# A change to a kernel

A Trainium2 kernel in Tile. Each change is traced through the code before it is run; then its result is given, and at the end why.

## The inputs

From the reference program:

~~~python
D_MODEL = 1024
BATCH = 1
SEQ = 256
DEPTH = 2
CHUNK = 64
N_A_LAYERS = DEPTH // 2
N_B_LAYERS = DEPTH - N_A_LAYERS
A_HEADS = 8
A_KEY_DIM = 128
A_VAL_DIM = D_MODEL // A_HEADS
A_FORGET_DIM = A_HEADS * A_KEY_DIM
A_IN_DIM = 2 * A_FORGET_DIM + 2 * D_MODEL
B_HEADS = 16
B_HEAD_DIM = D_MODEL // B_HEADS
B_DIM = B_HEADS * B_HEAD_DIM
B_PAST_CHUNKS = 8
B_BAND = (B_PAST_CHUNKS + 1) * CHUNK
REL_CLIP = 256
N_REL = REL_CLIP + CHUNK
FFN_DIM = -(-8 * D_MODEL // (3 * 256)) * 256
NORM_EPS = 1e-6
N_MOD = 6
MASK_VALUE = -1e30
MIN_FORGET = 1e-30
DEPTH_2 = 1
N_MIXERS = 4
N_HEADS = 16
GROUP_HEADS = N_HEADS // N_MIXERS
HEAD_DIM = D_MODEL // N_HEADS
GROUP_WIDTH = GROUP_HEADS * HEAD_DIM
MOBA_BLOCK = 256
MOBA_TOPK = 3
NSA_KV_HEADS = 1
NSA_CMP_LEN = 32
NSA_CMP_STRIDE = 16
NSA_CMP_HIDDEN = 2 * HEAD_DIM
NSA_SEL_BLOCK = 64
NSA_SEL_TOPN = 16
NSA_WINDOW = 512
DIFF_QK_DIM = HEAD_DIM // 2
SWA_KV_HEADS = 2
SWA_WINDOW = 128
D_FF = 4 * D_MODEL
CONV_WIDTH = 3
Q_BLOCK = 128
def setup_inputs(seed=0):
    out = dict(first_inputs(seed))
    for name, value in second_inputs(seed + 1).items():
        if name != "x":
            out[name + "_2"] = value
    return out
def setup_inputs(seed=0):
    import zlib
    import numpy as np
    out = dict(_drawn_inputs(seed))
    spreads = {}
    factors = {'norm_mix': 6.692,
     'norm_ffn': 4.598,
     'a_out_norm': 8.0,
     'kv_norm': 8.0,
     'kv_mod_b': 3.176,
     'attn_post_norm_2': 3.529,
     'ffn_pre_norm_2': 3.439,
     'ffn_post_norm_2': 52.672,
     'nsa_cmp_pos_k_2': 54.129,
     'nsa_cmp_b1_k_2': 200.0,
     'nsa_cmp_b1_v_2': 50.388,
     'diff_lambda_q1_2': 6.335,
     'diff_lambda_k1_2': 3.244,
     'diff_lambda_q2_2': 6.954,
     'diff_lambda_k2_2': 4.731,
     'diff_subln_2': 4.637,
     'swa_sinks_2': 117.296,
     'ffn_conv_b_2': 24.36,
     'nsa_cmp_w1_k_2': 3.253,
     'nsa_cmp_w2_k_2': 3.364,
     'nsa_cmp_pos_v_2': 6.331}
    for name, (base, spread) in spreads.items():
        noise = np.random.default_rng([zlib.crc32(name.encode()), seed]).standard_normal(out[name].shape)
        drawn = base * np.exp(spread * noise) if base else spread * noise
        out[name] = jnp.asarray(drawn.astype(out[name].dtype))
    for name, factor in factors.items():
        out[name] = (out[name] * factor).astype(out[name].dtype)
    return out
~~~

## The kernel

This version passes the check below. Parts that the changes do not touch are left out, as marked.

~~~python
import math
from contextlib import ExitStack
import numpy as np
import concourse.bass as bass
import concourse.tile as tile
from concourse import mybir
from concourse._compat import with_exitstack
F32 = mybir.dt.float32
F32R = mybir.dt.float32r
I32 = mybir.dt.int32
AF = mybir.ActivationFunctionType
OP = mybir.AluOpType
AX = mybir.AxisListType
P = 128
D = 1024
KT = 8
S = 256
# ... lines 18 to 20 left out
MASKED = -1e30
LEVELS = (64, 32, 16, 8, 4, 2, 1)
# ... lines 23 to 26 left out
RAW_BUFS = 7
WT_BUFS = 4
AHEAD = 2
UNIT = 1088
B2_ORDER = """
u50 sca u60 u51 u52 nq0 u53 ab:0 cx nq1 h0 h1 sc:0 col ex:0 u61 h2 h3 dq0 c0 fi:0 sc:1 c1 dq1 ex:1 c2 ab:2
fi:1 c3 dk0 tr:0 sc:2 ex:2 c4 dk1 sc:3 fi:2 c5 dv0 ab:4 tr:1 pv:0 dv1 pv:1 c6 ex:3 sq0 sc:4 tr:2 ne0 fi:3 ab:5
sq1 ex:4 sk0 ey:4 tr:3 ab:6 sc:5 fi:4 sk1 pv:2 pv:3 mi:4 ab:7 ex:5 mq0 ey:5 tr:4 fi:5 r0 sc:6 mq1 ex:6 fi:6
mi:5 sc:7 pv:4 mk0 mk1 ab:8 tr:5 ne1 no:4 ex:7 mv0 fi:7 pv:5 sc:8 tr:6 mv1 tr:7 no:5 r1 ab:9 ex:8 fi:8 P0 pv:6
sc:9 r3 P1 pv:7 tr:8 P2 ex:9 fi:9 P3 pv:8 tr:9 P4 P5 pv:9 r2 P6
"""
L1_ORDER = """
u0 v0 v1 y20 u1 u2 y21 u3 y22 v2 u4 ka0 u5 kb0 u6 u7 q2 u8 u9 ka1 qa0 y30 kb1 qb0 qa1 sc0 qb1 sc1 y31 y32 z2
ex0 ex1 ka2 fi0 sc2 v3 fi1 tr0 y33 y34 sc3 ex2 kb2 tr1 y35 fi2 y36 qa2 qb2 pv0 qa3 sc4 y37 qb3 sc5 ka3 ex4 q3
y40 y41 ex3 v4 pv1 y42 fi3 kb3 v5 ex5 tr2 sc6 fi4 tr3 pv2 fi5 ex6 sc7 tr4 y43 pv3 fi6 ex7 y44 fi7 v6 y45 v7
# ... lines 42 to 55 stand in the diff
    t = np.arange(P)[None, :]
    ident = np.eye(P, dtype=np.float32)
# ... lines 58 to 72 stand in the diff
        pair.append((si // (2 * h) == ti // (2 * h)) & (si % (2 * h) < h) & (ti % (2 * h) >= h))
    pair.append(si == ti)
    pair = np.concatenate(pair, 1).astype(np.int32)
    q = np.arange(P)[:, None]
    k = np.arange(S)[None, :]
    dist0 = q - k[:, :P]
    dist1 = q + P - k
    dist = np.concatenate([dist0, dist1], 1).astype(np.float32)
    causal = np.where(dist >= 0, dist, -MASKED).astype(np.float32)
    window = np.where((dist >= 0) & (dist < 128), dist, -MASKED).astype(np.float32)
    slopes = _slopes(1)
    end = np.arange(15) * 16 + 31
    tok = np.arange(2)[None, :, None] * P + np.arange(P)[:, None, None]
    ok = (end[None, None, :] <= tok)
    cb = np.zeros((P, 2, 2, 2, 15), np.float32)
    for e in range(2):
        for p in range(2):
            b = (-slopes[2 * p + e] * (tok - end).astype(np.float32)).astype(np.float32)
            cb[:, e, p] = np.where(ok, b, MASKED)
# ... lines 92 to 98 stand in the diff
class Unit:
    def __init__(self, k, w, pieces, raw=False):
        self.k, self.w, self.pieces, self.raw_only = k, w, pieces, raw
        self.raw = self.hi = self.lo = None
class Step:
    def __init__(self, fn, units=(), cost=1.0):
        self.fn, self.units, self.cost, self.before = fn, list(units), cost, None
def weave(main, side, start=0.0, end=1.0):
    if not side:
        return list(main)
# ... lines 109 to 120 left out
@with_exitstack
def kernel_body(ctx: ExitStack, tc: tile.TileContext, x, c, mod_w, mod_b, norm_mix, norm_ffn,
                      ffn_w_in, ffn_w_out, a_w_in, a_w_out, a_lb, a_out_norm, kv_norm, kv_mod_w,
                      kv_mod_b, kv_w, b_w_q, b_w_o, b_rel_bias, final_norm, attn_pre_norm_2,
                      attn_post_norm_2, ffn_pre_norm_2, ffn_post_norm_2, w_in_2, w_out_2,
                      nsa_cmp_pos_k_2, nsa_cmp_w1_k_2, nsa_cmp_b1_k_2, nsa_cmp_w2_k_2,
# ... lines 127 to 133 stand in the diff
    big = ctx.enter_context(tc.tile_pool(name="big", bufs=1))
    wts = ctx.enter_context(tc.tile_pool(name="wts", bufs=1))
    wk = ctx.enter_context(tc.tile_pool(name="wk", bufs=2))
    phase = {}
    ps = ctx.enter_context(tc.tile_pool(name="ps", bufs=1, space=bass.MemoryType.PSUM))
    ctx.enter_context(tc.manual_schedule())
    def slot(i, dt=F32, w=2048):
        return big.tile([P, w], dt, name=f"s{i}", tag=f"s{i}", bufs=1)
    def bank(tag="b", bufs=3):
        return ps.tile([P, 512], F32, name="pb_" + tag, tag=tag, bufs=bufs)
    def acc_bank():
        return bank("acc", 4)
# ... lines 146 to 150 left out
    def ph(w, name, bufs=2, dt=F32, tag=None):
        return phase["p"].tile([P, w], dt, name=name, tag=tag or name, bufs=bufs)
    def small(w, name, bufs=2, dt=F32):
        return wk.tile([P, w], dt, name=name, tag=name, bufs=bufs)
# ... lines 155 to 157 left out
    state = {"pos": 0, "dma": 0, "conv": 0, "conv_w": 0, "used_w": 0, "look": -1, "late": None}
    consumed = []
    def emit_dma(u):
        u.raw = wts.tile([P, UNIT], F32, name="w_raw", tag="w_raw", bufs=RAW_BUFS)[:, :u.k * u.w]
        u.raw = u.raw.rearrange("p (k w) -> p k w", k=u.k)
        for c0, w, ap, *pr in u.pieces:
            p0, p1 = pr or (0, P)
            SY.dma_start(u.raw[p0:p1, :, c0:c0 + w], ap)
    def emit_conv(u):
        n = u.k * u.w
        hi = wts.tile([P, UNIT], F32R, name="w_hi", tag="w_hi", bufs=WT_BUFS)[:, :n]
        lo = wts.tile([P, UNIT], F32R, name="w_lo", tag="w_lo", bufs=WT_BUFS)[:, :n]
        raw = u.raw.rearrange("p k w -> p (k w)")
        SC.copy(hi, raw)
        if state["late"] is None:
            DV.tensor_sub(lo, raw, hi.bitcast(F32))
        else:
            state["late"].append((lo, raw, hi.bitcast(F32)))
        u.hi = hi.rearrange("p (k w) -> p k w", k=u.k)
        u.lo = lo.rearrange("p (k w) -> p k w", k=u.k)
# ... lines 178 to 200 left out
        for st in steps:
# ... lines 202 to 204 left out
        for st in steps:
# ... lines 206 to 218 left out
    def unit_A(w, r0, c0, k=4, width=256):
# ... lines 220 to 228 left out
        PE.matmul(o, lhsT=whi, rhs=xhi, start=start, stop=False, skip_group_check=True)
        PE.matmul(o, lhsT=whi, rhs=xlo, start=False, stop=False, skip_group_check=True)
        PE.matmul(o, lhsT=wlo, rhs=xhi, start=False, stop=stop, skip_group_check=True)
    def lin_A(w, c0, act, evac, alloc=bank):
        box = {}
        def half(i, u):
            if i == 0:
                box["p"] = alloc()
            p = box["p"]
            xhi, xlo = act()
            for k in range(4):
                for m in range(2):
                    mm3(p[:, 256 * m:256 * m + 256], u.hi[:, k, P * m:P * m + P], u.lo[:, k, P * m:P * m + P],
                        xhi[:, 4 * i + k], xlo[:, 4 * i + k], i == 0 and k == 0 and m == 0, i == 1 and k == 3)
            if i == 1:
                evac(p)
        return [Step(lambda u: half(0, u), [unit_A(w, 0, c0)], 2.6),
                Step(lambda u: half(1, u), [unit_A(w, 512, c0)], 2.6)]
# ... lines 247 to 264 left out
    def out_proj(w, ks, operand, evac, nlast=2):
        box = {}
        def first(i, u):
            if i == 0:
                box["a"] = [acc_bank() for _ in range(4)]
            hi, lo = operand(ks[i])
            acc_pairs(box["a"], u, hi, lo, range(4), i == 0, False)
        n0 = len(ks) - nlast
        def last(*us):
            for j in range(4):
                for i, u in enumerate(us, n0):
                    hi, lo = operand(ks[i])
                    acc_pairs(box["a"], u, hi, lo, [j], False, i == len(ks) - 1)
                evac(j, box["a"][j])
        st = [Step(lambda u, i=i: first(i, u), [unit_row(w, P * ks[i])], 2.6) for i in range(n0)]
        st.append(Step(last, [unit_row(w, P * k) for k in ks[n0:]], 2.6 * nlast))
        return st
    early = cst.tile([P, 256], F32, name="early")
    ident, mean_d = early[:, 0:128], early[:, 128:256]
# ... lines 284 to 328 left out
    def vcol(n):
        o, r, _ = VB[n]
# ... lines 331 to 361 left out
        GP.dma_start(sinks_b, bass.AP(tensor=swa_sinks_2.tensor, offset=swa_sinks_2.offset, ap=[[0, P], [1, 4]]))
# ... lines 363 to 366 left out
        DV.tensor_scalar(ca, ca, 1.0, None, op0=OP.add)
# ... lines 368 to 370 left out
    def square(src, w=512):
        sq = small(512, "sq", 3)
        SC.activation(sq[:, :w], src, AF.Square)
        return sq
    def x_sum(b):
        sq = small(512, "sq", 3)
# ... lines 377 to 381 left out
        SC.activation(m, m, AF.Ln, bias=epsc, scale=1.0 / D)
        SC.activation(m, m, AF.Exp, scale=-0.5)
# ... lines 384 to 400 left out
    def stat_mm(st, sq, j, n=4):
# ... lines 402 to 404 left out
    def rstd_of(st, w=256, name="rstd", bufs=2):
        r = small(512, name, bufs)[:, :w]
        SC.activation(r, st, AF.Ln, bias=epsc, scale=1.0)
        SC.activation(r, r, AF.Exp, scale=-0.5)
# ... lines 409 to 428 left out
        DV.tensor_scalar(sinks_8, sinks_b, 8.0, None, op0=OP.mult)
# ... lines 430 to 436 left out
    def gemv(w, c0, dst, bias, on_pe=KT, tags=("ga", "ga")):
# ... lines 438 to 463 left out
        st = [Step(lambda u, k=k: acc(k, u), [unit_gemv(w, P * k, c0)], 0.5) for k in range(KT)]
# ... lines 465 to 468 left out
    def gemv_w(*a):
# ... lines 470 to 472 left out
    def gemv_mod(layer, i, gemv=gemv):
        return gemv(mod_w[layer], D * i, modT[layer][:, 8 * i:8 * i + 8], modb[layer][:, 8 * i:8 * i + 8])
# ... lines 475 to 477 left out
        DV.scalar_tensor_tensor(dst, sc, 1.0, gain, op0=OP.add, op1=OP.mult)
    ubox = {}
    def apply(*args):
        for _ in apply_parts(*args):
            pass
    def apply_parts(tag, slots, A, B, rstd, lag=0, k0=0, k1=KT):
# ... lines 484 to 487 left out
        hi, lo = ubox[tag]
# ... lines 489 to 508 left out
    def act(tag):
        return lambda: ubox[tag]
# ... lines 511 to 531 left out
    def residual(gate, stat, tables=False):
        def evac(j, p):
            for m in range(2):
                k = 2 * j + m
                DV.scalar_tensor_tensor(hT()[:, k], p[:, 256 * m:256 * m + 256], gate()[:, k:k + 1], hT()[:, k],
                                        op0=OP.mult, op1=OP.add)
            sq = square(hT()[:, 2 * j:2 * j + 2].rearrange("p k t -> p (k t)"))
# ... lines 539 to 542 left out
            stat[j] = sq
# ... lines 544 to 546 left out
    st0 = {}
# ... lines 548 to 550 left out
    def gemv_tile(k, i):
        c0 = P * (2 * i + k % 2)
        def acc(u):
            if i and k % 2 == 0:
                gbox["g"] = bank("gv", 1)
            for n in range(KT):
                j = n % 4
                PE.matmul(gbox["g"][32 * j:32 * j + 32, c0:c0 + P], lhsT=crep[:, n, :], rhs=u.raw[:, n, :],
                          start=n < 4, stop=n >= 4, tile_position=(0, 32 * j))
        ap = mod_w[0][:, D * i + P * k:D * i + P * k + P].rearrange("(k p) m -> p k m", p=P)
        return Step(acc, [Unit(KT, P, [(0, P, ap)], raw=True)], 0.6)
    def gemv_copy(i0=0, i1=2):
        if i1 == 2:
            gbox["s"] = small(512, "sig", 2)
        SC.copy(gbox["s"][:, 256 * i0:256 * i1], gbox["g"][:, 256 * i0:256 * i1])
    def gemv_sum(h, i0=0, i1=2):
        p = bank("gv", 1) if i1 - i0 == 2 else bank()
        for n in range(2 * i0, 2 * i1):
            PE.transpose(p[:, P * n:P * n + P], gbox["s"][:, P * n:P * n + P], ident)
        r = small(4, "gsum", 2)
        DV.tensor_reduce(r[:, 2 * i0:2 * i1], p.rearrange("p (n j r) -> p n j r", n=4, j=4)[:, 2 * i0:2 * i1, :, 0],
                         axis=AX.X, op=OP.add)
# ... lines 573 to 577 left out
    def u0_part(h, look):
        for i, _ in enumerate(apply_parts("u0", (1, 2), cols[:, 0:8], mod(0, 0), st0["r"], 0, 2 * h, 2 * h + 2)):
            if i == 0 and state["late"]:
                DV.tensor_sub(*state["late"].pop())
                state["late"] = None
        state["look"] = look
    xp = [Step(lambda j=j: x_prep(j)) for j in range(4)] + [Step(x_stat)]
    xs = [Step(lambda b=b: x_sum(b)) for b in range(2)]
    gq = [[gemv_tile(2 * h + e, i) for i in (1, 0) for e in range(2)] + [Step(gemv_copy), Step(lambda h=h: gemv_sum(h))]
          for h in range(4)]
    def first_conv():
        state["look"], state["late"] = 0, []
    steps += [Step(start_c)] + xs + xp[:2] + gq[0][:2] + [Step(vec_prep)]
    steps += [Step(lambda: gemv_copy(1, 2)), Step(lambda: gemv_sum(0, 1, 2))] + gq[0][2:3] + xp[4:]
    steps += gq[0][3:4] + [Step(lambda: gemv_copy(0, 1)), Step(lambda: gemv_sum(0, 0, 1))] + [Step(first_conv)]
    tab = {}
    LATE = 3 * P + 2 * 384 + 120 + 30 + 15
    late = cst.tile([P, LATE], F32, name="late")
    mean_h, mean_64 = late[:, 0:128], late[:, 128:256]
    causal, window = late[:, 256:640], late[:, 640:1024]
    cmp_bias, cmp_ok, flip = late[:, 1024:1144], late[:, 1144:1174], late[:, 1174:1302]
    pick15 = late[:, 1302:1317]
    one_lb, lb = cols[:, 8:16], cols[:, 16:24]
    def start_u():
# ... lines 602 to 612 stand in the diff
        z = small(KT, "lbz", 1)
        DV.tensor_sub(z, a, a)
        SC.activation(z, z, AF.Exp)
        r = small(KT, "lbr", 1)
        DV.reciprocal(r, z)
        DV.tensor_mul(z, z, r)
# ... lines 619 to 626 stand in the diff
        T["q"] = slot(3).rearrange("p (k t) -> p k t", k=KT)
        T["sg"] = slot(5).rearrange("p (k t) -> p k t", k=KT)
        T["k"] = slot(4).rearrange("p (k t) -> p k t", k=KT)
        T["f"] = slot(7).rearrange("p (k t) -> p k t", k=KT)
        v = slot(6)
        T["v"] = [v[:, 0:D], v[:, D:2 * D]]
    steps.append(Step(start_hgrn))
    qf, qf_evac, g_steps = [], [], []
    for j in range(4):
        def ev_q(p, j=j):
            SC.activation(T["q"][:, 2 * j:2 * j + 2].rearrange("p k t -> p (k t)"), p, AF.Silu)
        qf_evac.append(ev_q)
    def gates_of(sg, j):
        for m in range(2):
            h = 2 * j + m
            s_ = sg[:, 256 * m:256 * m + 256]
            DV.tensor_scalar(T["f"][:, h], s_, one_lb[:, h:h + 1], lb[:, h:h + 1], op0=OP.mult, op1=OP.add)
            DV.tensor_scalar(T["k"][:, h], s_, cols[:, 24 + h:25 + h], one_lb[:, h:h + 1], op0=OP.mult, op1=OP.add)
    def pair(n, j):
        return T[n][:, 2 * j:2 * j + 2].rearrange("p k t -> p (k t)")
    def sig_a(t):
        DV.tensor_scalar(t, t, 2.0 ** 60, None, op0=OP.min)
    def sig_b(t):
        SC.activation(t, t, AF.Ln, bias=ones[:, 0:1], scale=1.0)
        SC.activation(t, t, AF.Exp, scale=-1.0)
    for j in range(2):
        def ev_f(p, j=j):
            sg = small(512, "sig", 2)
            SC.activation(sg, p, AF.Sigmoid)
            gates_of(sg, j)
        qf_evac.append(ev_f)
    items = {}
# ... lines 659 to 665 stand in the diff
    for j in range(4):
        def ev_g(p, j=j):
# ... lines 668 to 674 stand in the diff
    G = {}
    first = {}
    def lin_first(h, a, u):
        xhi, xlo = ubox["u0"]
        if h == 0 and a == 0:
            for n in range(2):
                first[n] = acc_bank()
            for w, x_, k in ((u.hi, xhi, 0), (u.hi, xhi, 1), (u.hi, xlo, 0), (u.hi, xlo, 1), (u.lo, xhi, 0), (u.lo, xhi, 1)):
                for n in range(2):
                    for m in range(2):
                        c0 = 256 * n + P * m
                        PE.matmul(first[n][:, 256 * m:256 * m + 256], lhsT=w[:, k, c0:c0 + P], rhs=x_[:, k],
                                  start=m == 0 and k == 0 and w is u.hi and x_ is xhi, stop=False, skip_group_check=True)
            return
        for n in (2 * a, 2 * a + 1):
            if h == 0:
                first[n] = acc_bank() if n < 4 else bank()
            for k in range(2):
                for m in range(2):
                    c0 = 256 * (n % 2) + P * m
                    mm3(first[n][:, 256 * m:256 * m + 256], u.hi[:, k, c0:c0 + P], u.lo[:, k, c0:c0 + P],
# ... lines 696 to 698 left out
    lf = [[Step(lambda u, h=h, a=a: lin_first(h, a, u), [unit_A(wa, 256 * h, (0, 512, 1024)[a], 2, 512)], 2.6)
           for a in range(3)] for h in range(4)]
    for h in range(4):
        steps += [Step(lambda h=h: u0_part(h, LOOK if h == 3 else 1))] + [Step(start_w)] * (h == 3) + lf[h][:1]
        if h < 3:
# ... lines 704 to 706 left out
            if h == 2:
                steps += [Step(start_t)]
        else:
            steps += lf[h][1:]
    v_steps = []
    for j in range(2):
        def ev_v(pp, j=j):
# ... lines 714 to 772 stand in the diff
            else:
                AB[p] = AB[p - 2]
# ... lines 775 to 820 stand in the diff
    def hg_pv(p):
        b = acc_bank() if p < 3 else bank("gv", 1)
        OP_[p] = b
        for h in range(2):
            vs = [T["v"][i][:, P * (2 * p + h):P * (2 * p + h) + P] for i in range(2)]
            PE.matmul(b[:, 256 * h:256 * h + P], lhsT=vs[0], rhs=AB[p][:, 256 * h:256 * h + P], start=True, stop=True)
            PE.matmul(b[:, 256 * h + P:256 * h + 256], lhsT=vs[0], rhs=A1[p][:, P * h:P * h + P], start=h == 0,
                      stop=False, skip_group_check=True)
            PE.matmul(b[:, 256 * h + P:256 * h + 256], lhsT=vs[1], rhs=AB[p][:, 256 * h + P:256 * h + 256],
                      start=False, stop=True, skip_group_check=True)
    def hg_sq(p):
        OP_[p, "sq"] = square(OP_[p])
    def hg_st(p):
        st = acc_bank() if p < 3 else bank()
        PE.matmul(st, lhsT=mean_h, rhs=OP_[p, "sq"], start=True, stop=True)
        OP_[p, "st"] = st
    def hg_r(p):
        OP_[p, "r"] = rstd_of(OP_[p, "st"], 512)
    def hg_n(p):
        o = T["f"][:, 2 * p:2 * p + 2].rearrange("p k t -> p (k t)")
        DV.scalar_tensor_tensor(o, OP_[p], vcol("a_out_norm"), OP_[p, "r"], op0=OP.mult, op1=OP.mult)
        DV.tensor_mul(o, o, T["sg"][:, 2 * p:2 * p + 2].rearrange("p k t -> p (k t)"))
    def hg_o(p):
        if p == 0:
            T["ohi"] = slot(1, F32R).rearrange("p (k t) -> p k t", k=KT)
            T["olo"] = slot(2, F32R).rearrange("p (k t) -> p k t", k=KT)
        o = T["f"][:, 2 * p:2 * p + 2].rearrange("p k t -> p (k t)")
        hi = T["ohi"][:, 2 * p:2 * p + 2].rearrange("p k t -> p (k t)")
        lo = T["olo"][:, 2 * p:2 * p + 2].rearrange("p k t -> p (k t)")
        SC.copy(hi, o)
        OP_[p, "o"] = lo, o, hi
    def hg_ol(p):
        lo, o, hi = OP_[p, "o"]
        DV.tensor_sub(lo, o, hi.bitcast(F32))
    def ordered(items, order, name):
        order = order.split()
        assert sorted(order) == sorted(items), set(order) ^ set(items)
        return [s for key in order for s in items[key]]
    def S_(f, *a, cost=1.0):
# ... lines 860 to 876 stand in the diff
    stA = {}
    aproj = out_proj(a_w_out[0], list(range(KT)), lambda k: (T["ohi"][:, k], T["olo"][:, k]),
                     residual(lambda: mod(0, 2), stA))
# ... lines 880 to 886 stand in the diff
            items[f"q{i}"] = g[8:-1]
# ... lines 888 to 894 stand in the diff
        def first():
            if layer == 0:
                open_phase("mid")
                A_["flip"] = ph(P, "flip", 1, F32R)
                DV.tensor_copy(A_["flip"], flip)
            a_col(A, nffn[layer], mod(layer, 4))
        return first, lambda: apply(tag, slots, A, mod(layer, 3), stat["r"])
    def ffn(w_gate, c_gate, w_up, c_up, w_out, rounds, u, gated, hidden, down, down_last, mid=None):
        HB = {}
        gu = []
        for r in range(rounds):
# ... lines 906 to 909 left out
            gate, up = lin_A(w_gate, c_gate + 256 * r, u, ev_gate), lin_A(w_up, c_up + 256 * r, u, ev_up)
            if mid:
                up[0].before = lambda r=r: mid(HB[r])
            gu.append(gate + up)
        box = {}
        def dn(r, i, un):
            if r == 0 and i == 0:
                box["a"] = [acc_bank() for _ in range(4)]
# ... lines 918 to 921 left out
        st = list(gu[0])
        for r in range(1, rounds):
            st += gu[r]
            for i in range(2):
                st.append(Step(lambda un, r=r, i=i: dn(r - 1, i, un), [unit_row(w_out, 256 * (r - 1) + P * i)], 2.6))
        st.append(Step(dn_last, [unit_row(w_out, 256 * (rounds - 1) + P * i) for i in range(2)], 5.2))
        return st
    def split_hidden(r, hid):
        h = slot(5 + 2 * (r % 2), F32R)
        hi, lo = h[:, 0:512], h[:, 512:D]
        SC.copy(hi, hid)
        DV.tensor_sub(lo, hid, hi.bitcast(F32))
        return (hi.rearrange("p (m t) -> p m t", m=2), lo.rearrange("p (m t) -> p m t", m=2))
    def swi_gate(r, g):
        sg = small(512, "sig", 2)
# ... lines 937 to 960 left out
    def bias_turn(i, u):
        if i == 0:
            A_["bias"] = ph(4096, "bias", 1).rearrange("p (h c) -> p h c", h=16)
            GP.memset(A_["bias"][0:64, :, 192:256], MASKED)
        n = P if i < 3 else 64
        for s in range(2):
# ... lines 967 to 970 left out
            c0 = 64 * i + 32 * s
            SC.copy(A_["bias"][P - n:P, :, c0:c0 + 32], b[P - n:P].rearrange("p (c h) -> p h c", h=16))
# ... lines 973 to 1016 left out
        for blk, (cs, bias) in enumerate(((slice(0, P), b0), (slice(P, 384), b1))):
            DV.tensor_tensor_reduce(t[:, i, cs], bs[i][:, cs], bias, op0=OP.add, op1=OP.max, scale=1.0, scalar=init,
                                    accum_out=mx[:, 2 * blk + i:2 * blk + i + 1])
    def softmax_max(mx, scale, sinks=None):
# ... lines 1021 to 1058 left out
    def pv(o, pt, v0, v1, start, stop):
        PE.matmul(o, lhsT=v0, rhs=pt[:, 0:S], start=start, stop=False, skip_group_check=True)
# ... lines 1061 to 1095 left out
    items = {}
# ... lines 1097 to 1124 left out
    def final_residual(j, p):
# ... lines 1126 to 1131 left out
        hi, lo = ubox["b2"]
# ... lines 1133 to 1141 left out
        sq = square(hT()[:, 2 * j:2 * j + 2].rearrange("p k t -> p (k t)"))
        sf = ph(768, "att", 4)[:, 0:512]
        for k in ks:
            SC.activation(sf[:, 256 * (k % 2):256 * (k % 2) + 256], hT()[:, k], AF.Square,
                          scale=vcol("final_norm")[:, k:k + 1])
# ... lines 1147 to 1162 left out
    def b2_scale():
        stat_lag(4, [stD, stE])
        open_phase("b2")
        r1 = rstd_of(stD["p"][:, 0:256])
# ... lines 1167 to 1169 left out
        r2 = rstd_of(t)
# ... lines 1171 to 1248 left out
    def ev_u6(p):
# ... lines 1250 to 1252 left out
        gv = g.rearrange("p (b w) -> p b w", b=2)
        SC.activation(gv, B_["v6"][:, :, 128:140], AF.Exp, scale=-1.0)
        DV.tensor_scalar(g, g, 1.0, None, op0=OP.add)
# ... lines 1256 to 1273 left out
    def add_alibi(bs, key, scale, sinks=None, sinks8=None):
# ... lines 1275 to 1297 left out
    def m_pv(p):
        o = bank()
        for e in range(2):
            c0 = 64 * (2 * p + e)
# ... lines 1302 to 1319 left out
        DV.tensor_scalar(rb, rb, neg_lam, None, op0=OP.mult)
# ... lines 1321 to 1329 left out
    def d_pv(p):
        o = bank("gv", 1) if p else acc_bank()
        for e in range(2):
            c0 = 64 * (2 * p + e)
# ... lines 1334 to 1338 left out
        st = bank()
# ... lines 1340 to 1354 left out
    def c_hid(j, u):
        for l in range(8):
            g = l % 4
            for e in range(2):
                PE.matmul(B_["hid"][e][32 * g:32 * g + 32, 0:P], lhsT=B_["xp"][64 * e:64 * e + 64, 8 * j + l, :],
                          rhs=u.raw[64 * e:64 * e + 64, l, :], start=j == 0 and l < 4, stop=j == 3 and l >= 4,
                          tile_position=(64 * e, 32 * g), skip_group_check=True)
# ... lines 1362 to 1383 left out
        DV.tensor_scalar(z, z, 0.044715, 1.0, op0=OP.mult, op1=OP.add)
# ... lines 1385 to 1390 left out
        DV.tensor_scalar(z, z, 1.0, None, op0=OP.add)
# ... lines 1392 to 1416 left out
        DV.tensor_reduce(m8, s8, axis=AX.X, op=OP.max)
# ... lines 1418 to 1422 left out
        DV.tensor_reduce(r8, s8, axis=AX.X, op=OP.add)
# ... lines 1424 to 1447 left out
    def n_fin(it):
# ... lines 1449 to 1451 left out
        r2 = r.rearrange("p (b i) -> p b i", b=2)
# ... lines 1453 to 1455 left out
    def n_pv(it):
# ... lines 1457 to 1460 left out
        c0 = 0 if j == 1 else 64
# ... lines 1462 to 1478 left out
    def s_pv(p):
        o = bank("gv", 1)
        for e in range(2):
            c0 = 140 + 64 * p
# ... lines 1483 to 1494 left out
    def f2_evac(j, p):
        B_["y", j] = p
        sq = square(p)
# ... lines 1498 to 1503 left out
    def f2_start():
        st = bank()
# ... lines 1506 to 1508 left out
        hi = slot(1, F32R).rearrange("p (k t) -> p k t", k=KT)
        lo = slot(2, F32R).rearrange("p (k t) -> p k t", k=KT)
        ubox["f2"] = (hi, lo)
        pre = vcol("ffn_pre")
# ... lines 1513 to 1526 left out
        st = bank()
# ... lines 1528 to 1551 left out
    def down_B(acc, un, hi, lo, start, tbs=(0, 1), stop=False):
# ... lines 1553 to 1556 left out
    def down_B_last(acc, us, h):
        exp_tables()
        grow = [B_["grow"][:, 512 * i:512 * i + 512] for i in range(2)]
        for b in range(2):
            a = acc[2 * b:2 * b + 2]
            ss, o = small(4, "ss", 2), [ph(512, "ot", 4) for _ in range(2)]
            for i in range(2):
# ... lines 1564 to 1566 left out
                sq = small(512, "sq", 3)
                SC.activation(sq, a[i], AF.Square, accum_out=ss[:, i:i + 1])
                if i == 0:
                    DV.tensor_mul(o[0], a[0], grow[0])
            m = small(1, "ms", 2)
            DV.tensor_add(m, ss[:, 0:1], ss[:, 1:2])
            DV.tensor_mul(o[1], a[1], grow[1])
            SC.activation(m, m, AF.Ln, bias=epsc, scale=1.0 / D)
            SC.activation(m, m, AF.Exp, scale=-0.5)
            for i in range(2):
                DV.scalar_tensor_tensor(o[i], o[i], m, B_["xtok"][b][:, 512 * i:512 * i + 512], op0=OP.mult, op1=OP.add)
                SY.dma_start(out[0, P * b:P * b + P, 512 * i:512 * i + 512], o[i])
    def x_tok_step(b, j):
        if j == 0:
            B_.setdefault("xtok", []).append(slot(3 + b)[:, 0:D])
        p = bank("gv", 1)
        for i in range(4):
            PE.transpose(p[:, P * i:P * i + P], hT()[:, 4 * j + i, P * b:P * b + P], ident)
        SC.copy(B_["xtok"][b][:, 512 * j:512 * j + 512], p)
    def grow_load():
        B_["grow"] = ph(D, "grow", 1)
        GP.dma_start(B_["grow"], bass.AP(tensor=ffn_post_norm_2.tensor, offset=ffn_post_norm_2.offset,
# ... lines 1589 to 1591 left out
    fs = {"sc": {"m": m_sc, "d": d_sc, "n": n_sc, "s": s_sc}, "ex": {"m": m_ex, "d": d_ex, "n": n_ex, "s": s_ex},
          "fi": {"m": lambda p: ms_fin("m", p), "d": d_fin, "n": n_fin, "s": lambda p: ms_fin("s", p)},
          "pv": {"m": m_pv, "d": d_pv, "n": n_pv, "s": s_pv}, "ey": {"d": d_ex2}, "mi": {"d": d_mix},
          "no": {"d": d_norm}}
    items = {"sca": [Step(b2_scale)], "col": [Step(b2_cols)], "cx": [S_(c_x)]}
    for key, st in (("u5", p_u5), ("nq", p_nq), ("u6", p_u6), ("dq", p_dq), ("dk", p_dk), ("dv", p_dv), ("sq", p_sq),
                    ("sk", p_sk), ("mq", p_mq), ("mk", p_mk), ("mv", p_mv), ("P", proj[:7])):
        for n, s in enumerate(st):
            items[f"{key}{n}"] = [s]
    for i, it in enumerate(mixers):
        kind, p = it
        for key, by in fs.items():
# ... lines 1604 to 1606 left out
        if kind != "n" or p[1] == 2:
            items[f"ab:{i}"] = [S_(ab_step, it)]
    for n in range(4):
        items[f"h{n}"] = [Step(lambda u, n=n: c_hid(n, u), [unit_w1(n)], 0.6)]
        items[f"r{n}"] = [S_(b2_res, n)]
    for n, f in enumerate((c_copy, c_sum, c_act, c_act2, c_kv, c_sc, c_tr)):
# ... lines 1613 to 1615 left out
    steps += [Step(b2_start)] + ordered(items, B2_ORDER, "b2") + proj[7:]
    steps.append(Step(f2_start))
    f2 = ffn(ffn_w_gate_2[0], 0, ffn_w_up_2[0], 0, ffn_w_down_2[0], 16, act("f2"), conv_gate, mul_hidden, down_B, down_B_last, conv_gelu)
    steps += weave(f2, [S_(grow_load)] + [S_(x_tok_step, b, j) for b in range(2) for j in range(2)], 0.1, 0.7)
# ... lines 1620 to 1623 left out
_INS = ["x", "c", "mod_w", "mod_b", "norm_mix", "norm_ffn", "ffn_w_in", "ffn_w_out", "a_w_in", "a_w_out",
# ... lines 1625 to 1627 left out
        "nsa_cmp_pos_v_2", "nsa_cmp_w1_v_2", "nsa_cmp_b1_v_2", "nsa_cmp_w2_v_2", "diff_lambda_q1_2",
        "diff_lambda_k1_2", "diff_lambda_q2_2", "diff_lambda_k2_2", "diff_subln_2", "swa_sinks_2",
        "ffn_w_gate_2", "ffn_w_up_2", "ffn_conv_w_2", "ffn_conv_b_2", "ffn_w_down_2"]
def kernel(**inputs):
    import concourse.bacc as _bacc
    from concourse.bass_utils import run_bass_kernel_spmd
# ... lines 1634 to 1640 stand in the diff
        aps.append(nc.dram_tensor(name, a.shape, mybir.dt.from_np(a.dtype), kind="ExternalInput").ap())
    out = nc.dram_tensor("out_0_dram", (1, S, D), F32, kind="ExternalOutput").ap()
    with tile.TileContext(nc) as tc:
        kernel_body(tc, *aps, out)
    r = run_bass_kernel_spmd(nc, [arrays], core_ids=[0])
    return r.results[0]["out_0_dram"]
~~~

## The check

Each version is built for the chip and then run in the instruction-level simulator with its race detector on. The run must end, and the outputs must be finite and agree with the reference within bounds. A version can fail by a data race, a semaphore race, a deadlock, NaN or inf, wrong values, a read of memory that it has not written, or a refusal by the build. The simulator fills memory that was never written with NaN and refuses most reads of bytes that still belong to an earlier tile. Tile gives a tile its slot at its first write; tiles of one tag take their slots in the order in which the code first writes them, while other ready work may be reordered; a deadlock over slots is found when the kernel is built.

## Change 1, to the kernel above

~~~diff
--- before.py
+++ after.py
@@ -42,14 +42,12 @@
 tr5 o0 y46 y47 pv4 tr6 o1 o2 z3 q4 pv5 pv6 tr7 o3 pv7 z4 o4 o5
 """
 HG_ORDER = """
-la0 v0 lb0 lc0 v1 v2 h t0 tl0 v3 v4 e05 v5 e04 e02 e07 v6 e00 y20 v7 e06 la1 e03 e01 lb1 x07 x00 x06 f2 x04
-s00 lc1 x03 t1 m00 x05 x02 x01 c00 fa2 m01 m02 c01 s01 tl1 e17 c02 s02 y21 e11 e12 y22 e10 pv0 e13 fb2 sq0 e14
-y23 fc2 w0 y30 x12 q2 st0 e16 f3 e15 wa0 wb0 fa3 la2 x16 x10 wc0 x14 fb3 lb2 r0 y31 x13 x11 n0 w1 x15 x17 s10
-m10 y32 c10 s11 lc2 y40 y33 m12 wa1 s12 m11 fc3 w2 c11 la3 wa2 wb1 t2 c12 tl2 wc1 w3 e23 e27 e25 e24 y41 wa3
-pv1 e26 sq1 e22 x27 e20 x26 e21 lb3 st1 x20 z3 r1 s20 wb2 lc3 x22 m22 t3 x21 n1 x25 o0 x23 tl3 x24 m21 y42 m20
-c21 s22 z2 s21 o1 e36 e37 c20 e31 c22 ol0 e32 e33 pv2 y43 e30 e35 x30 q4 ol1 sq2 x32 x31 wc2 e34 x33 s30 st2
-r2 n2 x37 x34 x35 s32 a0 x36 wb3 a1 wc3 m30 s31 c30 m31 c31 m32 c32 z4 a2 pv3 o2 sq3 a3 st3 r3 ol2 n3 a4 o3 a5
-ol3
+d0 d1 s08 f20 s07 u06 s18 f21 s17 u16 s06 u05 c00 y20 f30 fa2 s16 u15 c10 s05 u04 f31 fb2 s15 u14 s04 u03 c01
+y21 v0 fc2 fa3 s14 u13 c11 s03 u02 d2 v1 fb3 s13 u12 s02 u01 c02 y22 v2 fc3 s12 u11 c12 s01 u00 d3 v3 s11 u10
+s00 y23 w00 pv0 sq0 s10 s28 q2 w01 pv1 sq1 s27 u26 st0 z2 v4 r0 wa0 s38 s26 u25 c20 y30 v5 wb0 st1 s37 u36 s25
+u24 v6 wc0 r1 n0 s36 u35 c30 s24 u23 c21 y31 v7 o0 s35 u34 s23 u22 w10 ol0 s34 u33 c31 s22 u21 c22 y32 w11 s33
+u32 s21 u20 wa1 w20 wb1 s32 u31 c32 s20 y33 w21 wc1 n1 pv2 sq2 s31 u30 z3 w30 o1 wa2 s30 st2 y40 w31 ol1 wb2 r2
+pv3 sq3 wc2 wa3 n2 y41 a0 st3 wb3 o2 y42 a1 wc3 r3 ol2 n3 y43 a2 o3 ol3 z4 a3 a4 a5
 """
 def _tables():
     s = np.arange(P)[:, None]
@@ -58,15 +56,6 @@
     mean_d = np.full((P, P), 1.0 / D, np.float32)
     mean_h = np.full((P, P), 1.0 / P, np.float32)
     mean_64 = np.where(s // 64 == t // 64, 1.0 / 64, 0.0).astype(np.float32)
-    def level(h):
-        r = (t // (2 * h)) * 2 * h + h - 1
-        up = t > r
-        return np.where(up, (s > r) & (s <= t), (s > t) & (s <= r)).astype(np.float32)
-    lv = {h: level(h) for h in LEVELS}
-    suf = (s > t).astype(np.float32)
-    pre = (s <= t).astype(np.float32)
-    span = [suf, lv[64], lv[32], lv[16], lv[8], lv[4], lv[2], lv[1], pre, lv[64], lv[32], lv[16]]
-    span = np.concatenate(span, 1)
     si, ti = s % 32, t[:, :32]
     pair = []
     for h in LEVELS[2:]:
@@ -92,7 +81,7 @@
     early = np.concatenate([ident, mean_d], 1)
     late = np.concatenate([mean_h, mean_64, causal, window, cb.reshape(P, -1),
                            ok.astype(np.float32).reshape(P, -1), ident[::-1], np.tile(np.eye(32, dtype=np.float32)[:, :15], (4, 1))], 1)
-    return early, span, pair, late
+    return early, pair, late
 def _slopes(mixer):
     sl = np.power(np.float32(2.0), np.arange(1, 17, dtype=np.float32) * np.float32(-8.0 / 16))
     return sl[mixer::4].astype(np.float32)
@@ -127,7 +116,7 @@
                       nsa_cmp_pos_v_2, nsa_cmp_w1_v_2, nsa_cmp_b1_v_2, nsa_cmp_w2_v_2,
                       diff_lambda_q1_2, diff_lambda_k1_2, diff_lambda_q2_2, diff_lambda_k2_2,
                       diff_subln_2, swa_sinks_2, ffn_w_gate_2, ffn_w_up_2, ffn_conv_w_2,
-                      ffn_conv_b_2, ffn_w_down_2, t_early, t_span, t_pair, t_late, out):
+                      ffn_conv_b_2, ffn_w_down_2, t_early, t_pair, t_late, out):
     nc = tc.nc
     PE, DV, SC, GP, SY = nc.tensor, nc.vector, nc.scalar, nc.gpsimd, nc.sync
     cst = ctx.enter_context(tc.tile_pool(name="cst", bufs=1))
@@ -602,11 +591,8 @@
         load_vectors()
     def start_t():
         open_phase("hg")
-        tab["m"] = ph(12 * P, "mtab", 1, F32R)
         tab["p"] = ph(6 * 32, "pairm", 1, I32)
         SY.dma_start(tab["p"], t_pair)
-        tab["raw"] = ph(4096, "x", 1)[:, 0:12 * P]
-        SY.dma_start(tab["raw"], t_span)
     def start_w():
         vec_prep2()
         a = vcol("a_lb")
@@ -619,8 +605,6 @@
         DV.tensor_sub(lb, z, z)
         DV.tensor_scalar(one_lb, lb, -1.0, 1.0, op0=OP.mult, op1=OP.add)
         DV.tensor_scalar(cols[:, 24:32], one_lb, -1.0, None, op0=OP.mult)
-    def hg_load():
-        DV.tensor_copy(tab["m"], tab["raw"])
     T = {}
     wa = a_w_in[0]
     def start_hgrn():
@@ -659,7 +643,8 @@
     for j in range(2, 4):
         def ev_f2(p, j=j):
             SC.activation(pair("k", j), p, AF.Exp, scale=-1.0)
-        items[f"f{j}"] = lin_A(wa, 1024 + 256 * j, act("u0"), ev_f2, acc_bank)
+        for n, st in enumerate(lin_A(wa, 1024 + 256 * j, act("u0"), ev_f2, acc_bank)):
+            items[f"f{j}{n}"] = [st]
         items[f"fa{j}"] = [Step(lambda j=j: sig_a(pair("k", j)))]
         items[f"fb{j}"] = [Step(lambda j=j: sig_b(pair("k", j)))]
         items[f"fc{j}"] = [Step(lambda j=j: gates_of(pair("k", j), j))]
@@ -668,7 +653,8 @@
             G[j] = small(512, "sq", 3)
             SC.activation(G[j], p, AF.Exp, scale=-1.0)
             DV.tensor_copy(pair("sg", j), p)
-        items[f"w{j}"] = lin_A(wa, 3072 + 256 * j, act("u0"), ev_g, acc_bank)
+        for n, st in enumerate(lin_A(wa, 3072 + 256 * j, act("u0"), ev_g, acc_bank)):
+            items[f"w{j}{n}"] = [st]
         items[f"wa{j}"] = [Step(lambda j=j: sig_a(G[j]))]
         items[f"wb{j}"] = [Step(lambda j=j: sig_b(G[j]))]
         items[f"wc{j}"] = [Step(lambda j=j: DV.tensor_mul(pair("sg", j), pair("sg", j), G[j]))]
@@ -714,59 +700,38 @@
             for b in range(2):
                 SC.copy(T["v"][b][:, 512 * j:512 * j + 512], pp[b])
         v_steps += lin_B(wa, 2048 + 512 * j, act("u0"), ev_v)
-    LF, X, AB, A1, CB, OP_ = {}, {}, {}, {}, {}, {}
-    def hg_la(p):
-        f, l2 = pair("f", p), small(512, "sig", 2)
-        DV.tensor_scalar(l2, f, 1e-30, 2.0 ** -60, op0=OP.max, op1=OP.min)
-        DV.tensor_scalar(f, f, 2.0 ** -60, None, op0=OP.max)
-        LF[p] = f, l2
-    def hg_lb(p):
-        f, l2 = LF[p]
-        SC.activation(l2, l2, AF.Ln, scale=2.0 ** 60)
-        SC.activation(f, f, AF.Ln)
-    def hg_lc(p):
-        f, l2 = LF[p]
-        DV.tensor_add(f, f, l2)
-        LF[p] = f
-    def hg_t(p):
-        b = bank()
-        for i in range(2):
-            for h in range(2):
-                PE.transpose(b[:, 256 * i + P * h:256 * i + P * h + P],
-                             LF[p][:, 256 * h + P * i:256 * h + P * i + P], ident)
-        hi = ph(512, "lfh", 2, F32R)
-        lo = ph(512, "lfl", 2, F32R)
-        SC.copy(hi, b)
-        LF[p] = (hi, lo, b)
-    def hg_tl(p):
-        hi, lo, b = LF[p]
-        DV.tensor_sub(lo, b, hi.bitcast(F32))
-    def hg_e(p, h, i, s):
-        if p not in X:
-            X[p] = ph(4096, "x", 1).rearrange("p (h l b t) -> p h l b t", h=2, l=8, b=2)
-        hi, lo, _ = LF[p]
-        b = bank()
-        c0 = 512 * s + (1024 if i == 1 and s == 0 else 0)
-        o = 256 * i + P * h
-        PE.matmul(b, lhsT=hi[:, o:o + P], rhs=tab["m"][:, c0:c0 + 512], start=True, stop=False)
-        PE.matmul(b, lhsT=lo[:, o:o + P], rhs=tab["m"][:, c0:c0 + 512], start=False, stop=True)
-        SC.activation(X[p][:, h, 4 * s:4 * s + 4, i, :], b.rearrange("p (l t) -> p l t", l=4), AF.Exp)
-    def hg_g(p, l):
-        q2 = T["q"][:, 2 * p:2 * p + 2]
-        k2 = T["k"][:, 2 * p:2 * p + 2]
+    AB, A1, CB, OP_ = {}, {}, {}, {}
+    DP, QP, SB = {}, {}, {}
+    def hg_d(p):
+        f = pair("f", p)
+        GP.tensor_scalar(f, f, 1e-30, 1.0, op0=OP.max, op1=OP.mult)
+        QP[p] = ph(512, "qp", 4)
+        GP.tensor_mul(QP[p], pair("q", p), f)
+        DP[p] = {1: f}
+        d, o = ph(504, "dp", 2), 0
+        for h in (2, 4, 8, 16, 32, 64):
+            two = DP[p][h // 2].rearrange("p (n s) -> p n s", s=2)
+            DP[p][h] = d[:, o:o + 512 // h]
+            GP.tensor_mul(DP[p][h], two[:, :, 0], two[:, :, 1])
+            o += 512 // h
+    def hg_u(p, l):
+        h = LEVELS[l]
+        d = DP[p][h]
+        k, q = pair("k", p), QP[p]
         if l == 0:
-            DV.tensor_mul(X[p][:, :, 0, 0, :], X[p][:, :, 0, 0, :], k2[:, :, 0:P])
-            DV.tensor_mul(X[p][:, :, 0, 1, :], X[p][:, :, 0, 1, :], q2[:, :, P:S])
+            d, k, q = (t.rearrange("p (h t) -> p h t", h=2) for t in (d, k, q))
+            GP.tensor_mul(k[:, :, 0:64], k[:, :, 0:64], d[:, :, 1:2].to_broadcast([P, 2, 64]))
+            DV.tensor_mul(q[:, :, 192:256], q[:, :, 192:256], d[:, :, 2:3].to_broadcast([P, 2, 64]))
             return
-        hs = LEVELS[l - 1]
-        e = X[p][:, :, l].rearrange("p h b t -> p h (b t)").rearrange("p h (n s t) -> p h n s t", s=2, t=hs)
-        kv = k2.rearrange("p h (n s t) -> p h n s t", s=2, t=hs)
-        qv = q2.rearrange("p h (n s t) -> p h n s t", s=2, t=hs)
-        DV.tensor_mul(e[:, :, :, 0, :], e[:, :, :, 0, :], kv[:, :, :, 0, :])
-        DV.tensor_mul(e[:, :, :, 1, :], e[:, :, :, 1, :], qv[:, :, :, 1, :])
-    def hg_s(p, ls):
-        b = acc_bank() if p < 3 else bank()
-        if ls == (0,):
+        n = 256 // h
+        d = d.rearrange("p (n s) -> p n s", s=2)
+        k, q = (t.rearrange("p (n s t) -> p n s t", s=2, t=h) for t in (k, q))
+        GP.tensor_mul(k[:, :, 0], k[:, :, 0], d[:, :, 1:2].to_broadcast([P, n, h]))
+        DV.tensor_mul(q[:, :, 1], q[:, :, 1], d[:, :, 0:1].to_broadcast([P, n, h]))
+    def hg_s(p, l):
+        k = pair("k", p)
+        q = pair("q", p) if l == 8 else QP[p]
+        if l == 8:
             if p < 2:
                 AB[p] = ph(512, f"ab{p}", 1)
                 GP.memset(AB[p], 0.0)
@@ -775,46 +740,45 @@
             A1[p] = ph(256, "a1", 2)
             CB[p] = ph(P, "cb", 2)
             GP.memset(CB[p], 0.0)
+        if l > 2:
+            if l % 2 == 0:
+                SB[p] = acc_bank() if p < 3 else bank()
+            b = SB[p]
+            for a in range(4):
+                for j in range(0, P, 32):
+                    o = P * (l % 2) + 32 * a
+                    PE.matmul(b[j:j + 32, o:o + 32], lhsT=k[:, P * a + j:P * a + j + 32],
+                              rhs=q[:, P * a + j:P * a + j + 32], start=True, stop=True, tile_position=(0, j))
+            return
+        b = acc_bank() if p < 3 else bank()
+        if l == 0:
             for h in range(2):
-                PE.matmul(b[:, P * h:P * h + P], lhsT=X[p][:, h, 0, 0, :], rhs=X[p][:, h, 0, 1, :], start=True,
-                          stop=True)
+                PE.matmul(b[:, P * h:P * h + P], lhsT=k[:, 256 * h:256 * h + P], rhs=q[:, 256 * h + P:256 * h + 256],
+                          start=True, stop=True)
             SC.copy(A1[p], b[:, 0:256])
             return
         ab = AB[p].rearrange("p (a t) -> p a t", a=4)
-        if ls == (1,):
+        if l == 1:
             for a in range(4):
-                g = X[p][:, a // 2, 1, a % 2, :]
-                PE.matmul(b[0:64, 64 * a:64 * a + 64], lhsT=g[:, 0:64], rhs=g[:, 64:P], start=True, stop=True)
+                PE.matmul(b[0:64, 64 * a:64 * a + 64], lhsT=k[:, P * a:P * a + 64], rhs=q[:, P * a + 64:P * a + P],
+                          start=True, stop=True)
             SC.copy(ab[0:64, :, 64:P], b[0:64, 0:256].rearrange("p (a t) -> p a t", a=4))
             return
-        if ls == (2,):
-            for a in range(4):
-                g = X[p][:, a // 2, 2, a % 2, :]
-                for j in (0, 64):
-                    PE.matmul(b[j:j + 32, 32 * a:32 * a + 32], lhsT=g[:, j:j + 32], rhs=g[:, j + 32:j + 64],
-                              start=True, stop=True, tile_position=(0, j))
+        for a in range(4):
             for j in (0, 64):
-                SC.copy(ab[j:j + 32, :, j + 32:j + 64], b[j:j + 32, 0:P].rearrange("p (a t) -> p a t", a=4))
-            return
-        for i, l in enumerate(ls):
-            for a in range(4):
-                h, blk = a // 2, a % 2
-                gl = gr = X[p][:, h, l, blk, :] if l < 8 else None
-                if l == 8:
-                    gl = T["k"][:, 2 * p + h, P * blk:P * blk + P]
-                    gr = T["q"][:, 2 * p + h, P * blk:P * blk + P]
-                for j in range(0, P, 32):
-                    PE.matmul(b[j:j + 32, P * i + 32 * a:P * i + 32 * a + 32], lhsT=gl[:, j:j + 32],
-                              rhs=gr[:, j:j + 32], start=True, stop=True, tile_position=(0, j))
-        LF[p, ls] = b
+                PE.matmul(b[j:j + 32, 32 * a:32 * a + 32], lhsT=k[:, P * a + j:P * a + j + 32],
+                          rhs=q[:, P * a + j + 32:P * a + j + 64], start=True, stop=True, tile_position=(0, j))
+        for j in (0, 64):
+            SC.copy(ab[j:j + 32, :, j + 32:j + 64], b[j:j + 32, 0:P].rearrange("p (a t) -> p a t", a=4))
     def hg_c(p, ls):
         ab = AB[p].rearrange("p (a t) -> p a t", a=4)
-        b = LF[p, ls]
-        for i, l in enumerate(ls):
+        b = SB[p]
+        for l in ls:
             m = tab["p"][:, 32 * (l - 3):32 * (l - 2)]
+            o = P * (l % 2)
             DV.copy_predicated(CB[p].rearrange("p (a t) -> p a t", a=4), m[:, None, :].to_broadcast([P, 4, 32]),
-                               b[:, P * i:P * i + P].rearrange("p (a t) -> p a t", a=4))
-        if ls[-1] == 8:
+                               b[:, o:o + P].rearrange("p (a t) -> p a t", a=4))
+        if ls[-1] == 3:
             for j in range(0, P, 32):
                 (DV.tensor_copy if j < 64 else SC.copy)(ab[j:j + 32, :, j:j + 32],
                                                        CB[p][j:j + 32].rearrange("p (a t) -> p a t", a=4))
@@ -860,17 +824,16 @@
         return Step(lambda: f(*a), [], cost)
     def item(key, f, *a):
         items[key] = [S_(f, *a)]
-    LS = ((3, 4), (5, 6), (7, 8))
+    LS = ((8, 7), (6, 5), (4, 3))
     for p in range(4):
-        for n, f in (("la", hg_la), ("lb", hg_lb), ("lc", hg_lc), ("t", hg_t), ("tl", hg_tl), ("pv", hg_pv),
-                     ("sq", hg_sq), ("st", hg_st), ("r", hg_r), ("n", hg_n), ("o", hg_o), ("ol", hg_ol)):
+        for n, f in (("d", hg_d), ("pv", hg_pv), ("sq", hg_sq), ("st", hg_st), ("r", hg_r), ("n", hg_n), ("o", hg_o),
+                     ("ol", hg_ol)):
             item(f"{n}{p}", f, p)
-        for n in range(8):
-            item(f"e{p}{n}", hg_e, p, n // 2 % 2, n % 2, n // 4)
-            item(f"x{p}{n}", hg_g, p, n)
+        for l in range(9):
+            item(f"s{p}{l}", hg_s, p, l)
+        for l in range(7):
+            item(f"u{p}{l}", hg_u, p, l)
         for n in range(3):
-            item(f"s{p}{n}", hg_s, p, (n,))
-            item(f"m{p}{n}", hg_s, p, LS[n])
             item(f"c{p}{n}", hg_c, p, LS[n])
     for n in range(8):
         items[f"v{n}"] = v_steps[n:n + 1]
@@ -880,7 +843,7 @@
     for n in range(6):
         items[f"a{n}"] = aproj[n:n + 1]
     for i in (2, 3, 4):
-        g = gemv_mod(0, i, gemv_w if i in [2, 4] else gemv)
+        g = gemv_mod(0, i, gemv_w if i == 2 else gemv)
         for n in range(4):
             items[f"y{i}{n}"] = g[2 * n:2 * n + 2]
         if g[8:-1]:
@@ -888,7 +851,6 @@
         items[f"z{i}"] = g[-1:]
     g05 = gemv_mod(0, 5)
     steps += [Step(exp_tables), Step(lambda: SY.dma_start(late, t_late))]
-    items["h"] = [Step(hg_load)]
     steps += ordered(items, HG_ORDER, "hg") + g05[:8 - NF] + aproj[6:]
     def apply_ffn(tag, slots, layer, stat, off_col):
         A = cols[:, off_col:off_col + 8]
@@ -1634,7 +1596,7 @@
     nc = _bacc.Bacc("TRN2", target_bir_lowering=False, num_devices=1)
     arrays, aps = {}, []
     host = [(n, np.ascontiguousarray(inputs[n])) for n in _INS]
-    host += list(zip(("t_early", "t_span", "t_pair", "t_late"), _tables()))
+    host += list(zip(("t_early", "t_pair", "t_late"), _tables()))
     for n, a in host:
         name = f"in_{n}_dram"
         arrays[name] = np.ascontiguousarray(a)
~~~

### Trace

1. Hunks in order.
   - `HG_ORDER` is rewritten: `la/lb/lc/t/tl/e/x/m/h` keys go, `d`, `u`, `s{p}{l}` and split `f`/`w` keys arrive.
   - `_tables` drops `level` and `span`; the signature and host list follow and drop `t_span`.
   - `start_t` drops tags `mtab` and the raw part of `x`; `hg_load` goes.
   - `f{j}` and `w{j}` become two items each (`acc` banks, `k` and `sg` slots, tag `sq`).
   - `hg_la..hg_g` are replaced by `hg_d` (tags `qp` x4, `dp` x2, in place on slot 7) and `hg_u` (in place on slot 4 and `QP`).
   - `hg_s` takes one level; levels 3 to 8 go in pairs into PSUM bank `SB[p]`. `hg_c` reads `SB[p]`.
   - `LS` is reversed, the item loops are rebuilt, and gemv 4 uses `gemv`.

2. Names first. `t_span` leaves the signature and the zip, and `span` the return tuple, together: three arrays, three names, same order. `LF`, `X`, `tab["m"]` and `tab["raw"]` have no remaining printed reader. `ordered` asserts key equality. For p=0 the order holds s08..s00, u06..u00, c00, c01, c02 and d0; p=3 holds s38..s30, u36..u30, c30..c32 and d3. f20, f21, f30, f31 and w00..w31 are all present, as are y20..y23, z2..z4 and q2. `q4` is gone, which fits `gemv` for i=4 if its list has only eight steps and a last one (the tail of `gemv` is left out). The key check is consistent on the printed lines.

3. Does `hg_d` fit its buffers? `two` at h=2 has 256 pairs, so 256 columns, then 128, 64, 32, 16 and 8: total 504, equal to the `dp` width. All operands are SBUF, which GpSimd may use; its ban is on PSUM. `mtab` (6144 bytes), `x`, `lfh` and `lfl` leave the phase, while `qp` adds 8192 and `dp` 4032 bytes: `x` alone held 16384, so space shrinks.

4. Is the decay algebra right? At h=1, s7 multiplies raw k by `QP = q*f`, giving f[t] for t odd and s even, as needed. `u06` then scales even k by odd f and odd q by even f, so s6 (h=2) sees suffix and inclusive prefix. Middle trip u03 (h=8): n=32, shapes [P,32,8] and a [P,32,1] broadcast. Last, u00: `d` at h=64 has four entries per head; k 0:64 takes index 1 and q 192:256 takes index 2, so k[0:128] by q[128:256] is the cross-block product. The algebra closes. Floors at 1e-30 may make products underflow to 0, which is finite.

5. Do GpSimd's in-place writes race the matmuls that read k? Every operand is a pool tile, so Tile records s07's read against u06's write and orders them. GpSimd following GpSimd is on pool tiles too, so Tile orders it as well; the Trainium skill's warning concerns partitions that a different core wrote. Closed.

6. Who owns `SB[p]` between `hg_s` and `hg_c`? The lines are `if l % 2 == 0: SB[p] = acc_bank() if p < 3 else bank()`, then `b = SB[p]`, and in `hg_c`, `b = SB[p]` followed by `o = P * (l % 2)`. One dictionary key per p, replaced at l=8, 6 and 4. Question: does every `c{p}{n}` run before the next replacement?

7. Steps are concatenated in key order by `ordered`. The first keys read: `d0 d1 s08 f20 s07 u06 s18 f21 s17 u16 s06 u05 c00 y20 f30 fa2 s16 u15 c10 s05`.
   - s08: SB[0] = bank A; columns 0:128 are written.
   - s07: odd, so still A; columns 128:256 are written.
   - s06: l=6 is even, so SB[0] = bank B, a new tile; its columns 0:128 are written with level 6.
   - c00: `LS[0]` is (8, 7), and `b` is now bank B. Level 8 takes `b[:, 0:128]`, which holds level-6 products; level 7 takes `b[:, 128:256]`.
   - s05, which fills bank B columns 128:256, comes only after c00, with y20, f30, fa2, s16, u15 and c10 in between.

8. Could anything else have written B's columns 128:256? `hg_s` with l=6 gives `o = P * 0 + 32 * a`, at most 96, so columns end at 128. There is no memset of the bank. B is a fresh `acc` tile taking over a slot that earlier accumulators used. So `DV.copy_predicated` at level 7 reads 128 columns that this tile never wrote; they belong to an earlier tile or were never written. The mask does not save it, because the operand `b[:, o:o + P]` is read, and for h=1 the mask's ones also select from it.

9. Might Tile move s05 ahead of c00? A dependency is drawn from code order: c00 reads columns 128:256 of the tile before s05 writes them, so the later write must stay after that read. No schedule repairs this.

10. The other places repeat it. c10 runs after s16 and before s15. c01 follows s04, so it reads the bank of levels 4 and 3 before s03. c11 follows s14. c20 runs after `s26 u25` and before s25; c30 follows `s36 u35`. The last, c02, follows s03 with no further replacement, and is sound.

11. Could the build stop first over slots? Tag `acc` has 4 buffers: s08, f2, s18, s06, then f3 as fifth. A's only accessors are s08 and s07, so its slot is released without a reader. f2 ends with its evacuation in f21. No cycle appears at this point. Tile positions `(0, j)` with 32-column outputs match each output's start partition.

12. Weighing: the first fault met in order is c00's level-7 read of bank B, columns 128:256, before any write in that tile, certain on every schedule. Wrong sums from the level-8 mix-up would follow, but the simulator refuses the read earlier. The forecast is a read of memory that is unwritten or another tile's.

Verdict before the run: it reads memory that it has not written, or goes out of bounds (chance of passing: 4 in 100).

### Result

The version deadlocked.

~~~text
DeadlockException: Deadlock detected!
Tile dp_1292 (needed by I-1293, InstTensorTensor from kernel.py::715) is waiting for a slot of tag 'dp' (without tag= or offset=, a tile's tag is its name) of pool 'hg' (bufs=2); all of that tag's slots are held by dp_886, dp_896.
Tile w_raw_1362 (needed by I-1363, InstDMACopy from kernel.py::154) is waiting for a slot of tag 'w_raw' (without tag= or offset=, a tile's tag is its name) of pool 'wts' (bufs=7); all of that tag's slots are held by w_raw_1066, w_raw_1072, w_raw_1217, w_raw_1223, w_raw_1225, w_raw_1352, w_raw_1356.
Tile pb_acc_1331 (needed by I-1332, InstMatmult from kernel.py::769) is waiting for a slot of tag 'acc' of pool 'ps' (bufs=4); all of that tag's slots are held by pb_acc_1190, pb_acc_1227, pb_acc_1228, pb_acc_1250.
If the tiles on a line above must be live at the same time, raise bufs= for their tag or give some of them another tag.
  line 1605, in kernel: with tile.TileContext(nc) as tc:
~~~

## Trying a fix

`dp` has two buffers, held by `d0` and `d1`. `d2` precedes `u01` and `u00`, the last readers of `d0`'s tile, in GpSimd's order. Line 769 is `s02`: its fifth `acc` tile faces `s04`'s, the likely two of `v0` and `s14`'s. `c02` would free one, but follows `u01`'s Vector write, which awaits `s02`'s read. The `w_raw` line is likely a consequence. The new `HG_ORDER` caused this. Keying `SB` would only lengthen lifetimes, and the banks are full, so the order must change: each `c` before the next `SB` replacement (steps 7 and 10), `d2` and `d3` after `u00` and `u10`. Same slip: `s26` behind the tiles of `pv0`, `pv1` and `v4`; `o0` takes slots 1 and 2 before the last `w` reads `u0`. `z4` goes before `pv3`.

~~~diff
--- before.py
+++ after.py
@@ -43,10 +43,10 @@
 """
 HG_ORDER = """
-d0 d1 s08 f20 s07 u06 s18 f21 s17 u16 s06 u05 c00 y20 f30 fa2 s16 u15 c10 s05 u04 f31 fb2 s15 u14 s04 u03 c01
-y21 v0 fc2 fa3 s14 u13 c11 s03 u02 d2 v1 fb3 s13 u12 s02 u01 c02 y22 v2 fc3 s12 u11 c12 s01 u00 d3 v3 s11 u10
-s00 y23 w00 pv0 sq0 s10 s28 q2 w01 pv1 sq1 s27 u26 st0 z2 v4 r0 wa0 s38 s26 u25 c20 y30 v5 wb0 st1 s37 u36 s25
-u24 v6 wc0 r1 n0 s36 u35 c30 s24 u23 c21 y31 v7 o0 s35 u34 s23 u22 w10 ol0 s34 u33 c31 s22 u21 c22 y32 w11 s33
-u32 s21 u20 wa1 w20 wb1 s32 u31 c32 s20 y33 w21 wc1 n1 pv2 sq2 s31 u30 z3 w30 o1 wa2 s30 st2 y40 w31 ol1 wb2 r2
-pv3 sq3 wc2 wa3 n2 y41 a0 st3 wb3 o2 y42 a1 wc3 r3 ol2 n3 y43 a2 o3 ol3 z4 a3 a4 a5
+d0 d1 s08 f20 s07 u06 c00 s18 f21 s17 u16 c10 s06 u05 y20 f30 fa2 s16 u15 s05 u04 c01 f31 fb2 s15 u14 c11 s04 u03
+y21 v0 fc2 fa3 s14 u13 s03 u02 c02 v1 fb3 s13 u12 c12 s02 u01 y22 v2 fc3 s12 u11 s01 u00 d2 v3 s11 u10 d3
+s00 y23 w00 pv0 sq0 s10 s28 q2 w01 wa0 s27 u26 c20 st0 z2 wb0 wc0 r0 n0 v4 s38 s26 u25 y30 v5 s37 u36 c30 s25
+u24 c21 v6 s36 u35 s24 u23 y31 v7 s35 u34 c31 s23 u22 c22 w10 pv1 sq1 s34 u33 s22 u21 y32 w11 wa1 st1 r1 s33
+u32 c32 s21 u20 wb1 wc1 n1 w20 s32 u31 s20 y33 w21 wa2 pv2 sq2 s31 u30 z3 w30 wb2 s30 y40 w31 st2 wc2 r2 n2 o0
+y41 wa3 wb3 wc3 ol0 y42 o1 y43 ol1 z4 pv3 a0 sq3 o2 a1 st3 ol2 a2 r3 a3 n3 a4 o3 a5 ol3
 """
 def _tables():
~~~

Every key stays once. In code order `dp` never has more than two live tiles, `acc` never more than four (at `s14`, and from `a0` on), and tag `sq` peaks at three. Each `c` now finds its own pair's bank, and `o0` follows `w31` and `v7`. No buffer is added, so space does not grow. The remaining risk lies in left-out lines: the weight look-ahead, the banks of `gemv` and `lin_B`, and values that no completed run has tested. Chance of passing: 77 in 100.

The patched version passed the check.

The run confirms that the patched version builds and agrees with the reference; it was not run on a chip. The moves for `s26`, `o0` and `z4` rest on left-out lines, and no run tested them alone. The patch cures the fault; it gives up part of the overlap, as `d2` waits behind `u00` and `pv1` behind `v7`. "so the order must change" says more than was shown. More buffers in `ph(504, "dp", 2)` would remove the `dp` wait, and keying `SB` would keep the pairs apart. Whether the `acc` wait and the likely one at `o0` could be mended under the old order was not tried.

## Why change 1 failed

The rule, stated with the check, is that a tile waits for a free slot at its first write. In code order the queues then deadlock if the last reader that would free one stands behind that wait.

Before the change there was no `dp` tile. The old `hg_s` also used `acc_bank()`, but there `v7` precedes `s00`, so `v` held no bank then, and one step filled both levels of a pair.

On a chip. The build stops while the instructions are being ordered, so no program exists and nothing reaches a chip.

The trace in hindsight. Step 11 stopped too soon: "No cycle appears at this point" holds at `f3`, but the order goes on to `s02`, where the fifth `acc` tile waits. Step 10 leaves out `c21` and `c31`, which likewise follow `s24` and `s34`. Step 3 added up the 504 columns and the bytes of `dp` but never counted live tiles against 2.

Step 12's "certain on every schedule" assumed that a schedule exists. The bank mix-up of steps 7 to 10 is a sound second fault in the printed code, but no run reached it. The patched version lacks it, since each `c` now comes before `SB[p]` is replaced.

No step visited `o0`, placed before `w31`. That is a likely further cycle, not run alone; the patched version places `o0` after `w31`.

To carry over. When a reordering interleaves several chains, count for every tag the tiles whose last reader or writer comes later than the next first write, through the whole order, and compare with `bufs`. Where the count reaches `bufs`, ask whether the last reader or writer that would free a slot stands behind the wait, in the same queue or through other waits; only then is it a deadlock. Do this before judging what the values would be.
